# A change to a kernel

A Trainium2 kernel in raw Bass. Each change is traced through the code before it is run; then its result is given, and at the end why.

## The inputs

From the reference program:

~~~python
D_MODEL = 1024
BATCH = 1
SEQ = 512
DEPTH = 2
EPS = 1e-6
RWKV_HEADS = 8
RWKV_HEAD_DIM = 64
RWKV_DIM = RWKV_HEADS * RWKV_HEAD_DIM
DECAY_LORA = 64
AAA_LORA = 64
GATE_LORA = 160
RWKV_IN = 3 * RWKV_DIM + DECAY_LORA + AAA_LORA + GATE_LORA
GN_EPS = 64e-5
MLA_HEADS = 4
MLA_NOPE = 64
MLA_ROPE = 32
MLA_QK = MLA_NOPE + MLA_ROPE
MLA_V = 64
MLA_DIM = MLA_HEADS * MLA_V
Q_LORA = 192
KV_LORA = 128
MLA_IN = Q_LORA + KV_LORA + MLA_ROPE
ROPE_THETA = 10000.0
Q_BLOCK = 128
GMLP_GROUPS = 4
GMLP_GROUP_DIM = 64
GMLP_DIM = GMLP_GROUPS * GMLP_GROUP_DIM
CHUNK = 128
GMLP_IN = 2 * GMLP_DIM
N_IN = RWKV_IN + MLA_IN + GMLP_IN
D_MIX = RWKV_DIM + MLA_DIM + GMLP_DIM
MEM_TOKENS = 256
MEM_HEADS = 4
MEM_HEAD_DIM = 64
MEM_DIM = MEM_HEADS * MEM_HEAD_DIM
N_GROUPS = 4
EXPERTS_PER_GROUP = 8
N_EXPERTS = N_GROUPS * EXPERTS_PER_GROUP
TOP_K = 2
D_EXPERT = 512
MOE_BLOCK = 128
kernel_name = 'hybrid_rwkv7_mla_gmlp_memxattn_hmoe'
~~~

The reference program's inputs, by name, type and shape:

~~~text
x: float32 [1, 512, 1024]
mem: float32 [1, 256, 1024]
positions: int32 [1, 512]
norm_mix_g: float32 [2, 1024]
w_in: float32 [2, 1024, 2688]
shift_mu: float32 [2, 1824]
rwkv_w0: float32 [2, 512]
rwkv_w_up: float32 [2, 64, 512]
rwkv_a0: float32 [2, 512]
rwkv_a_up: float32 [2, 64, 512]
rwkv_g_up: float32 [2, 160, 512]
rwkv_k_k: float32 [2, 512]
rwkv_k_a: float32 [2, 512]
rwkv_r_k: float32 [2, 8, 64]
rwkv_ln_g: float32 [2, 512]
rwkv_ln_b: float32 [2, 512]
mla_q_norm_g: float32 [2, 192]
mla_w_uq: float32 [2, 192, 384]
mla_kv_norm_g: float32 [2, 128]
mla_w_ukv: float32 [2, 128, 512]
mla_q_g: float32 [2, 96]
mla_k_g: float32 [2, 96]
gmlp_v_norm_g: float32 [2, 256]
gmlp_ws: float32 [2, 4, 128, 128]
gmlp_b: float32 [2, 4, 128]
w_out: float32 [2, 1024, 1024]
mem_norm_g: float32 [1024]
mem_w_kv: float32 [1024, 512]
mem_k_g: float32 [64]
norm_mem_g: float32 [2, 1024]
mem_w_q: float32 [2, 1024, 256]
mem_q_g: float32 [2, 64]
mem_w_o: float32 [2, 256, 1024]
norm_ffn_g: float32 [2, 1024]
moe_w_group: float32 [2, 1024, 4]
moe_b_group: float32 [2, 4]
moe_w_expert: float32 [2, 1024, 32]
moe_b_expert: float32 [2, 32]
moe_w1: float32 [2, 32, 1024, 512]
moe_w3: float32 [2, 32, 1024, 512]
moe_w2: float32 [2, 32, 512, 1024]
~~~

## The kernel

This version passes the check below. Parts that the changes do not touch are left out, as marked.

~~~python
import numpy as np
import concourse.bass as bass
from concourse import mybir
from contextlib import ExitStack
F32 = mybir.dt.float32
I32 = mybir.dt.int32
ALU = mybir.AluOpType
ACT = mybir.ActivationFunctionType
AX = mybir.AxisListType.X
P = 128
DEPTH, SEQ, D = 2, 512, 1024
NT = SEQ // P
# ... lines 13 to 15 left out
RH, RN = 8, 64
# ... lines 17 to 51 left out
def build(nc, xT_d, memT_d, pos_d, inv_d, colp_d, memcol_d, w_in_d, lora_d, gup_d, gup2_d, wuq_d, wukv_d, wsT_d,
          gb_d, w_out_d, wkv_d, wm_d, wr_d, br_d, we_d, out_d):
    ctx = ExitStack()
    with ctx:
# ... lines 56 to 81 left out
        B = [ctx.enter_context(nc.psum_tensor(f"bank{i}", [P, 512], F32)) for i in range(8)]
# ... lines 83 to 91 left out
        before = sb("before", [P, P])
# ... lines 93 to 96 left out
        lvl = sb("lvl", [P, 5, 32])
# ... lines 98 to 153 left out
        with nc.Block() as block:
# ... lines 155 to 164 left out
            def _(eng):
# ... lines 166 to 168 left out
                def keep(t, pattern, base, cm, op, other):
                    g(eng.affine_select(out=t, in_=t, compare_op=op, fill=other, base=base, pattern=pattern,
# ... lines 171 to 192 left out
                for L in range(5):
                    b = 2 << L
                    v = wide[:, L, :].rearrange("p (a j) -> p a j", j=b)
                    keep(v, [[-2 * b, 64 // b], [0, b]], 0, 1, ALU.is_ge, 0.0)
                    keep(v, [[2 * b, 64 // b], [0, b]], b, -1, ALU.is_gt, 0.0)
                for R in (slice(0, 64), slice(64, P)):
                    odd = slice(R.start // 2, R.stop // 2)
                    g(eng.tensor_copy(lvl[R, :, :], wide[R, 0:5, odd]))
                    g(eng.tensor_copy(pair[R, :], wide[R, 5, odd]))
                    g(eng.tensor_copy(eye[R, :], ident[R, R]))
# ... lines 203 to 209 left out
                g(eng.iota(slot_iota[:, :], pattern=[[1, SEQ]], base=0, channel_multiplier=0,
                           allow_small_or_imprecise_dtypes=True))
                g(eng.iota(slot0[:, :], pattern=[[CAP, NE]], base=0, channel_multiplier=0,
# ... lines 213 to 218 left out
            def _(eng):
# ... lines 220 to 224 left out
                v(eng.tensor_tensor(ang.rearrange("p (i j) -> p i j", i=NT),
                                    pf.unsqueeze(2).to_broadcast([P, NT, HALF]),
                                    small[:, 0:HALF].unsqueeze(1).to_broadcast([P, NT, HALF]), ALU.mult))
# ... lines 228 to 314 left out
        with nc.Fori(0, DEPTH) as layer:
# ... lines 316 to 341 left out
            def norm_spread(eng, n0):
                eng.wait_ge(s_rr, n0 + 1)
                for i in range(NT):
                    last = nc.tensor.transpose(B[4][:, i * P:(i + 1) * P],
                                               rs4[:, i:i + 1].to_broadcast([P, P]), ident[:, :])
# ... lines 347 to 371 left out
            def head_spread(out, src):
                for e in range(2):
                    last = nc.tensor.matmul(out[RN * e:RN * (e + 1), :], src[:, e:e + 1].to_broadcast([P, RN]),
# ... lines 375 to 415 left out
            with nc.Block() as block:
# ... lines 417 to 432 left out
                def _(eng):
# ... lines 434 to 436 left out
                    for i in range(NT):
                        v = head_give[:, :, :].rearrange("p c (e n) -> p c e n", e=2)
                        g(eng.affine_select(out=v, in_=v, compare_op=ALU.not_equal, fill=1.0, base=-32 * i,
# ... lines 440 to 505 left out
                def _(eng):
# ... lines 507 to 542 left out
                    v(eng.tensor_tensor(chunks(X5), chunks(X5),
                                        small[:, 0:16].unsqueeze(2).to_broadcast([P, 16, P]), ALU.subtract))
# ... lines 545 to 622 left out
                        for k in range(KD):
                            if n == 0:
                                eng.wait_ge(s_h, k + 1)
                            last = nc.tensor.matmul(B[n % 4][0:w, :], ins_units[unit][:, k, u0:u0 + w], hT[:, k, :],
                                                    start=k == 0, stop=k == KD - 1)
                        last.then_inc(s_pj, 1)
                        if n in between:
                            between[n]()
                    eng.wait_ge(s_win[5], 16)
                    for i in range(NT):
                        n = NTILE + i
                        eng.wait_ge(s_pad, n - 3)
                        for k in range(KD):
                            last = nc.tensor.matmul(B[n % 4][:, 0:288], hT[:, k, i * P:(i + 1) * P],
                                                    ins_units[5][:, k, :], start=k == 0, stop=k == KD - 1)
                        last.then_inc(s_pj, 1)
                        if n in between:
                            between[n]()
            big = [ring[:, n, :].rearrange("p (h m t) -> p h m t", h=RH, m=4) for n in range(2)]
            XU = [ring_view(2, 1024 * n, 1024).rearrange("p (h t) -> p h t", h=RH) for n in range(2)]
            XUc = ring_view(2, 2048, 1024).rearrange("p (h t) -> p h t", h=2 * RH)
            XLc = ring_view(2, 3072, 1024).rearrange("p (h t) -> p h t", h=2 * RH)
            h_flat = hT[:, :, :].rearrange("p k t -> p (k t)")
            Vt, Bt, Kt = [[h_flat[:, 512 * (3 * n + q):512 * (3 * n + q) + 512] for n in range(2)] for q in range(3)]
            T1c = ring_view(4, 1280, 512).rearrange("p (h t) -> p h t", h=2 * RH)
            T1j = ring_view(4, 1792, 1024).rearrange("p (h t) -> p h t", h=2 * RH)
            Wm = [ap.rearrange("p (h t) -> p h t", h=RH) for ap in (ring_view(4, 0, 512), h_flat[:, 3584:4096])]
            Um = ring_view(4, 512, 512).rearrange("p (h t) -> p h t", h=RH)
            ST = ring_view(5, 0, 256).rearrange("p (c t) -> p c t", c=RC)
            Stmp = ring_view(4, 1024, 256).rearrange("p (c t) -> p c t", c=RC)
            STb = [ap.rearrange("p (c t) -> p c t", c=RC) for ap in (ring_view(4, 3328, 512), h_flat[:, 3072:3584])]
            s_bz, s_wb, s_kv = sem("state_blocks_zeroed"), sem("tril_ak_v"), sem("state_kv")
            s_wbc = sem("tril_ak_v_copied")
            s_tr, s_tc = sem("chunk_transposed"), sem("chunk_copied")
            s_g4, s_gm = sem("products_done"), sem("products_masked")
            s_a0, s_am = sem("a_products_done"), sem("a_products_kept")
            s_xi, s_xz = sem("inverse_start_by_pool"), sem("inverse_zeroed")
            s_x0, s_xt, s_xc = sem("inverse_start"), sem("inverse_flipped"), sem("inverse_flip_copied")
            s_xd, s_xe = sem("inverse_flipped_by_dve"), sem("inverse_diagonal_copied")
            s_t1, s_tm, s_u1, s_xa = sem("level_a"), sem("level_a_masked"), sem("level_b"), sem("level_added")
            s_w, s_wc, s_u, s_uc = sem("w_done"), sem("w_copied"), sem("u_done"), sem("u_copied")
            s_y, s_yc, s_st, s_stc = sem("y_done"), sem("y_copied"), sem("state_done"), sem("state_kept")
            HALVES = (slice(0, 64), slice(64, P))
            def odd(ap, L):
                return ap.rearrange("p h (a two j) -> p h a two j", two=2, j=2 << L)[:, :, :, 1, :]
            def odd1(ap, L):
                return ap.rearrange("p (a two j) -> p a two j", two=2, j=2 << L)[:, :, 1, :]
            def packed(ap, L):
                return ap.rearrange("p (h a j) -> p h a j", h=4, j=2 << L)
            def packed1(ap, L):
                return ap.rearrange("p (a j) -> p a j", j=2 << L)
            def four(ap):
                return ap.rearrange("p (h t) -> p h t", h=4)
            def quarter(ap, q):
                return ap[:, 4 * q:4 * q + 4, :]
            def start_block(eng, step, s):
                for R in HALVES:
                    step(eng.tensor_tensor(even(XLc[R, RH * s:RH * s + RH, :]), even(big[s][R, :, 0, R]),
                                           pair[R, :].unsqueeze(1).to_broadcast([64, RH, 32]), ALU.mult))
                x = even(XLc[:, RH * s:RH * s + RH, :])
                return eng.tensor_tensor(x, x, even1(eye[:, :]).unsqueeze(1).to_broadcast([P, RH, 32]), ALU.add)
            def even(ap):
                return ap.rearrange("p h (a two) -> p h a two", two=2)[:, :, :, 0]
            def even1(ap):
                return ap.rearrange("p (a two) -> p a two", two=2)[:, :, 0]
            with nc.Block() as block:
                @block.tensor
                def _(eng):
                    def outputs(n):
                        s, tok = n % 2, slice(n * P, (n + 1) * P)
                        for c in range(RC):
                            o = slice(c * P, (c + 1) * P)
                            if n:
                                nc.tensor.matmul(B[6 + s][:, o], STb[s][:, c, :], rT[:, c, tok], start=True,
                                                 stop=False)
                            for m, Z in ((3, fours(Vt[s])), (2, fours(flat(Um)))):
                                for e in range(2):
                                    rows = slice(64 * e, 64 * e + 64)
                                    last = nc.tensor.matmul(B[6 + s][rows, o], Z[:, c, rows],
                                                            big[s][:, 2 * c + e, m, :], start=n == 0 and m == 3,
# ... lines 703 to 709 stand in the diff
                        for s in range(2):
                            n = n0 + s
                            tok = slice(n * P, (n + 1) * P)
                            for c in range(RC):
                                g = RH * n + 2 * c
                                if n0 and s and c == 0:
                                    eng.wait_ge(s_yc, 2)
                                for e in range(2):
                                    rows = slice(64 * e, 64 * e + 64)
                                    last = nc.tensor.matmul(B[6 * s + e][:, c * P:(c + 1) * P], AT[rows, c, tok],
                                                            BT[rows, c, tok], start=True, stop=True)
                                if c == RC - 1:
                                    last.then_inc(s_a0, 1)
                                if g >= 4:
                                    eng.wait_ge(s_gm, g - 2)
                                for m, (lt, rt) in enumerate(((kT, AT), (BT, rT), (kT, rT))):
                                    for e in range(2):
                                        rows = slice(64 * e, 64 * e + 64)
                                        last = nc.tensor.matmul(B[2 + (g + e) % 4][:, m * P:(m + 1) * P],
                                                                lt[rows, c, tok], rt[rows, c, tok], start=True,
                                                                stop=True)
                                last.then_inc(s_g4, 1)
                        eng.wait_ge(s_am, 2 * n0 + 4)
                        for s in range(2):
                            n = n0 + s
                            tok = slice(n * P, (n + 1) * P)
                            for q, src in enumerate((vT, BT, kT)):
                                i = 3 * n + q
                                if i >= 2:
                                    eng.wait_ge(s_tc, i - 1)
                                for c in range(RC):
                                    last = nc.tensor.transpose(B[i % 2][:, c * P:(c + 1) * P], src[:, c, tok],
                                                               ident[:, :])
                                last.then_inc(s_tr, 1)
# ... lines 744 to 772 stand in the diff
                                                           XU[s][0:64, 4 * (q % 2) + i, 0:64], ident[0:64, 0:64])
                            last.then_inc(s_xt, 1)
                            for i in range(4):
                                last = nc.tensor.matmul(B[q][0:64, i * 64:(i + 1) * 64],
                                                        big[s][64:128, 4 * (q % 2) + i, 0, 0:64],
# ... lines 778 to 784 stand in the diff
                                                        T1j[0:64, 4 * q + i, :], start=True, stop=True)
                            last.then_inc(s_u1, 1)
                        if n0 == 0:
                            eng.wait_ge(s_xz, 1)
                        for s in range(2):
                            for h in range(RH):
                                last = nc.tensor.matmul(B[s][:, h * 64:(h + 1) * 64], big[s][:, h, 1, :],
                                                        Vt[s][:, h * 64:(h + 1) * 64], start=True, stop=True)
                            last.then_inc(s_wb, 1)
# ... lines 794 to 800 stand in the diff
                                    last = nc.tensor.matmul(B[4][:, c * P:(c + 1) * P], AT[:, c, tok],
                                                            STb[n % 2][:, c, :], start=True, stop=True)
                                last.then_inc(s_w, 1)
                            if s:
                                outputs(n - 1)
                            if n < NT - 1:
                                for h in range(RH):
                                    rows = slice(64 * (h % 2), 64 * (h % 2) + 64)
                                    hs = slice(h * 64, (h + 1) * 64)
                                    last = nc.tensor.matmul(B[5][rows, (h // 2) * 64:(h // 2) * 64 + 64],
                                                            Kt[s][:, hs], Vt[s][:, hs], start=True, stop=True)
                                last.then_inc(s_kv, 1)
                            if n:
                                eng.wait_ge(s_wc, n)
                            else:
                                eng.wait_ge(s_wbc, 1)
                            for h in range(RH):
                                last = nc.tensor.matmul(B[2][:, h * 64:(h + 1) * 64], XU[s][:, h, :], Wm[s][:, h, :],
                                                        start=True, stop=True)
                            last.then_inc(s_u, 1)
                            eng.wait_ge(s_uc, n + 1)
                            if n < NT - 1:
                                for h in range(RH):
                                    rows = slice(64 * (h % 2), 64 * (h % 2) + 64)
                                    last = nc.tensor.matmul(B[3][rows, (h // 2) * 64:(h // 2) * 64 + 64],
                                                            Bt[s][:, h * 64:(h + 1) * 64], Um[:, h, :], start=True,
                                                            stop=True)
                                last.then_inc(s_st, 1)
                        outputs(n0 + 1)
                @block.gpsimd
                def _(eng):
                    eng.memset(STb[0], 0.0).then_inc(s_bz, 1)
                    eng.memset(STb[1], 0.0).then_inc(s_bz, 1)
# ... lines 834 to 840 stand in the diff
                                              .unsqueeze(1).to_broadcast([64, 2 * RH, 32])))
                        eng.wait_ge(s_am, 2 * n0 + 2)
                        start_block(eng, g, 0).then_inc(s_xi, 1)
                        eng.wait_ge(s_xi, n0 // 2 + 1)
                        if n0 == 0:
                            g(eng.memset(XU[0][64:128, :, 0:64], 0.0))
                            g(eng.memset(XU[1][64:128, :, 0:64], 0.0))
                            eng.sem_inc(s_xz, 1)
                @block.scalar
                def _(eng):
                    for n0 in (0, 2):
                        if n0:
                            eng.wait_ge(s_y, n0)
                        for s in range(2):
                            eng.wait_ge(s_a0, n0 + s + 1)
                            for e in range(2):
                                eng.activation(big[s].rearrange("p (c two) m t -> p two c m t", two=2)[:, e, :, 0, :],
                                               four(B[6 * s + e][:, :]), ACT.Copy).then_inc(s_am, 1)
                        for i in range(3 * n0, 3 * n0 + 6):
                            dst = (Vt, Bt, Kt)[i % 3][(i // 3) % 2]
# ... lines 861 to 867 stand in the diff
                            last.then_inc(s_xe, 1)
                        for q in range(4):
                            eng.wait_ge(s_xt, 2 * n0 + q + 1)
                            eng.activation(quarter(XLc, q)[0:64], four(B[4 + q][0:64, 0:256]),
                                           ACT.Copy).then_inc(s_xc, 1)
                        for s in range(2):
                            eng.wait_ge(s_wb, n0 + s + 1)
                            eng.activation(flat(Wm[s]), B[s][:, :], ACT.Copy).then_inc(s_wbc, 1)
                        for s in range(2):
                            n = n0 + s
                            eng.wait_ge(s_u, n + 1)
                            eng.activation(flat(Um), B[2][:, :], ACT.Copy).then_inc(s_uc, 1)
                            if s:
                                eng.wait_ge(s_y, n)
                                eng.activation(rT[:, :, (n - 1) * P:n * P], fours(B[6][:, :]),
                                               ACT.Copy).then_inc(s_yc, 1)
                        eng.wait_ge(s_y, n0 + 2)
                        eng.activation(rT[:, :, (n0 + 1) * P:(n0 + 2) * P], fours(B[7][:, :]),
                                       ACT.Copy).then_inc(s_yc, 1)
                @block.vector
                def _(eng):
                    v = vch.on(eng)
                    k = 0
                    for n0 in (0, 2):
                        if n0:
                            eng.wait_ge(s_y, n0)
                        def start_flip(s):
                            return eng.transpose(XUc[:, RH * s:RH * s + RH, :].rearrange("p h t -> p (h t)"),
                                                 XLc[:, RH * s:RH * s + RH, :].rearrange("p h t -> p (h t)"))
                        for s in range(2):
                            n = n0 + s
                            for h in range(RH):
                                g = RH * n + h
                                eng.wait_ge(s_g4, g // 2 + 1)
                                eng.tensor_tensor(big[s][:, h, 1:4, :],
                                                  B[2 + g % 4][:, 0:3 * P].rearrange("p (m t) -> p m t", m=3),
                                                  mask4[:, 1:4, :], ALU.mult).then_inc(s_gm, 1)
                                if s and h == 5:
                                    eng.wait_ge(s_xi, n0 // 2 + 1)
                                    start_flip(0).then_inc(s_x0, 1)
# ... lines 908 to 945 stand in the diff
                            n = n0 + s
                            if n:
                                eng.wait_ge(s_w, n)
                                eng.wait_ge(s_wbc, n + 1)
                                eng.tensor_tensor(flat(Wm[s]), B[4][:, :], flat(Wm[s]), ALU.add).then_inc(s_wc, 1)
                            if n == NT - 1:
                                continue
                            eng.wait_ge(s_kv, n + 1)
                            kv, bu = [B[b][:, 0:256].rearrange("p (c t) -> p c t", c=RC) for b in (5, 3)]
                            if n:
                                v(eng.tensor_tensor(Stmp, kv, ST[:, :, :], ALU.add))
                            else:
                                v(eng.tensor_copy(Stmp, kv))
                                eng.wait_ge(s_bz, 2)
                            eng.wait_ge(s_st, n + 1)
                            v(eng.tensor_tensor(Stmp, bu, Stmp, ALU.add))
                            for e in range(2):
                                rows = slice(64 * e, 64 * e + 64)
                                last = eng.tensor_tensor(STb[(n + 1) % 2][rows, :, 64 * e:64 * e + 64], Stmp[rows],
                                                         fexp[rows, :, n:n + 1].to_broadcast([64, RC, RN]), ALU.mult)
                            last.then_inc(s_stc, 1)
                            if n < NT - 2:
                                v(eng.tensor_tensor(ST[:, :, :], Stmp,
                                                    fexp[:, :, n:n + 1].to_broadcast([P, RC, RN]), ALU.mult))
            s_gn1, s_gn2, s_gn3, s_gn4 = sem("gn_mean"), sem("gn_centred"), sem("gn_squared"), sem("gn_var")
            s_gn5, s_gn6, s_gg = sem("gn_root"), sem("gn_factors"), sem("gate_done")
            s_gn7 = sem("gn_factors_spread")
            s_gz = sem("gn_factors_zeroed")
            gn_var, gn_rs = ring_view(1, 0, P), ring_view(1, 512, 512)
            with nc.Block() as block:
                @block.gpsimd
                def _(eng):
                    eng.memset(gn_rs, 0.0).then_inc(s_gz, 1)
                @block.tensor
                def _(eng):
                    for c in range(RC):
                        nc.tensor.matmul(B[c][:, :], head_mean[:, :], rT[:, c, :], start=True,
                                         stop=True).then_inc(s_gn1, 1)
                    eng.wait_ge(s_gn3, RC)
                    heads_summed(B[4], X1).then_inc(s_gn4, 1)
                    def gate(c):
                        nc.tensor.matmul(B[c][:, :], gup_w[:, c * P:(c + 1) * P], gd, start=True, stop=False)
                        nc.tensor.matmul(B[c][:, :], gup2_w[:, c * P:(c + 1) * P], sg2, start=False,
                                         stop=True).then_inc(s_gg, 1)
                    gate(0)
                    eng.wait_ge(s_gn5, 1)
                    for c in range(RC):
                        heads_given(B[4 + c], c, gn_rs).then_inc(s_gn7, 1)
                    for c in range(1, RC):
                        gate(c)
                @block.scalar
                def _(eng):
                    for c in range(RC):
                        eng.wait_ge(s_gn2, c + 1)
                        eng.activation(X1[:, c, :], rT[:, c, :], ACT.Square).then_inc(s_gn3, 1)
                    eng.activation(small[:, 628:629], epsc[:, 0:1], ACT.Sqrt)
                    eng.wait_ge(s_gz, 1)
                    eng.wait_ge(s_gn6, 1)
                    root_by_tile(eng, gn_rs, gn_var).then_inc(s_gn5, 1)
                @block.vector
                def _(eng):
                    v = vch.on(eng)
                    for c in range(RC):
                        eng.wait_ge(s_gn1, c + 1)
                        eng.tensor_tensor(rT[:, c, :], rT[:, c, :], B[c][:, :], ALU.subtract).then_inc(s_gn2, 1)
                    for c in range(RC):
                        if c == 0:
                            eng.wait_ge(s_gn4, 1)
                            v(eng.tensor_scalar(gn_var, B[4][:, 0:P], 1.0 / RN, GN_EPS, ALU.mult, ALU.add))
                            eng.reciprocal(gn_var, gn_var).then_inc(s_gn6, 1)
                        eng.wait_ge(s_gn7, c + 1)
                        v(eng.scalar_tensor_tensor(out=X2[:, c, :], in0=rT[:, c, :], scalar=col("ln_g", c),
                                                   in1=B[4 + c][:, :], op0=ALU.mult, op1=ALU.mult))
                        v(eng.scalar_tensor_tensor(out=X2[:, c, :], in0=X2[:, c, :], scalar=col("ln_b", c),
                                                   in1=bonus[:, c, :], op0=ALU.add, op1=ALU.add))
                        eng.wait_ge(s_gg, c + 1)
                        v(eng.tensor_tensor(hT[:, c, :], X2[:, c, :], B[c][:, :], ALU.mult))
            end_stage()
            q_sb = ring_view(0, 0, 1536).rearrange("p (i h n) -> p i h n", i=NT, h=HEADS)
            k_sb = ring_view(0, 1536, 1536).rearrange("p (i h n) -> p i h n", i=NT, h=HEADS)
# ... lines 1026 to 1093 left out
            with nc.Block() as block:
# ... lines 1095 to 1106 left out
                def _(eng):
# ... lines 1108 to 1114 left out
                    eng.tensor_tensor(wsm, wsm, mask4[:, 2:3, :].to_broadcast([P, 4, P]),
# ... lines 1116 to 1172 left out
                def _(eng):
# ... lines 1174 to 1183 left out
                    cos_b = cosT[:, :, :].unsqueeze(2).to_broadcast([P, NT, HEADS, HALF])
                    sin_b = sinT[:, :, :].unsqueeze(2).to_broadcast([P, NT, HEADS, HALF])
# ... lines 1186 to 1191 left out
                    v(eng.tensor_copy(k_sb[:, :, :, NOPE:QK], kr[:, :, :].unsqueeze(2).to_broadcast(
# ... lines 1193 to 1213 left out
                    for z, t in enumerate((q_sb, k_sb)):
                        f = t.rearrange("p i h n -> p (i h) n")
                        eng.tensor_tensor(f, f, qk_rs[:, 16 * z:16 * z + 16].unsqueeze(2).to_broadcast(
                            [P, 16, QK]), ALU.mult).then_inc(s_qn, 1)
                    f = gv.rearrange("p i (g n) -> p (i g) n", n=RN)
                    eng.tensor_tensor(f, f, g_rs.unsqueeze(2).to_broadcast([P, 16, RN]), ALU.mult).then_inc(s_gn, 1)
# ... lines 1220 to 1231 left out
                    for c in range(2):
                        eng.wait_ge(s_sp, c + 1)
                        v(eng.scalar_tensor_tensor(out=gtmp.rearrange("p (n t) -> p n t", t=P),
                                                   in0=B[6 + c][:, :].rearrange("p (n t) -> p n t", t=P),
                                                   scalar=col("gv_g", c),
                                                   in1=gbb[:, c:c + 1, :].to_broadcast([P, NT, P]),
# ... lines 1238 to 1353 left out
            def norm_x(eng, v, h):
                eng.wait_ge(s_xe, 4 * (h + 1))
                v(eng.reciprocal(smx[:, 4 * h:4 * h + 4], smx[:, 4 * h:4 * h + 4]))
                eng.tensor_tensor(Px[h % 2], Px[h % 2],
                                  smx[:, 4 * h:4 * h + 4].unsqueeze(2).to_broadcast([P, NT, MEM]),
# ... lines 1359 to 1522 left out
            def bc(ap, n):
                return ap.unsqueeze(2).to_broadcast([P, NT, n])
            def row(ap, n):
                return ap.unsqueeze(1).to_broadcast([P, NT, n])
            with nc.Block() as block:
# ... lines 1528 to 1577 left out
                def _(eng):
# ... lines 1579 to 1594 left out
                    v(eng.tensor_tensor(em.rearrange("p i (g n) -> p i g n", g=NG),
                                        lg[:, :, NG:NG + NE].rearrange("p i (g n) -> p i g n", g=NG),
                                        gt.unsqueeze(3).to_broadcast([P, NT, NG, EPG]), ALU.add))
# ... lines 1598 to 1658 left out
            def select(eng, z, ranks):
                return eng.tensor_tensor(selg[z].rearrange("p i (e s) -> p i e s", e=GE),
                                         slot_iota[:, 0:CAP].unsqueeze(1).unsqueeze(1).to_broadcast([P, NT, GE, CAP]),
                                         ranks.rearrange("p e i -> p i e").unsqueeze(3).to_broadcast([P, NT, GE, CAP]),
# ... lines 1663 to 1665 left out
            def xg_out(z, part):
                return xgg[z][:, 2 * part:2 * part + 2, :].rearrange("p k s -> p (k s)")
            with nc.Block() as block:
# ... lines 1669 to 1691 left out
                def _(eng):
                    def gather_part(part):
                        if part >= 2:
                            eng.wait_ge(s_xg, part - 1)
                        for k in (2 * part, 2 * part + 1):
                            last = pe_gather_k(0, k, b_gather[part % 2])
# ... lines 1698 to 1756 left out
                def _(eng):
# ... lines 1758 to 1760 left out
                    for part in range(GE):
                        eng.wait_ge(s_g, part + 1)
                        eng.tensor_copy(xg_out(0, part), b_gather[part % 2][:, :]).then_inc(s_xg, 1)
# ... lines 1764 to 1783 left out
                    v(eng.tensor_tensor(more_t, slot_iota[0:1, 0:MORE].unsqueeze(2).to_broadcast([1, MORE, NE]),
                                        more_cum.unsqueeze(1).to_broadcast([1, MORE, NE]), ALU.is_ge))
# ... lines 1786 to 1788 left out
                    v(eng.tensor_tensor(more_t, more_t, more_x.unsqueeze(1).to_broadcast([1, MORE, NE]), ALU.mult))
# ... lines 1790 to 1819 left out
            with nc.If(n_more > 0):
                with nc.Fori(0, n_more) as j:
                    e = nc.values_load(smalli[0:1, bass.ds(16 + j, 1)], min_val=0, max_val=NE - 1)
                    b = nc.values_load(smalli[0:1, bass.ds(32 + j, 1)], min_val=1, max_val=SEQ // CAP - 1)
                    with nc.Block() as block:
# ... lines 1825 to 1850 left out
                                                 stop=True).then_inc(o_sem["add"], 1)
# ... lines 1852 to 1862 left out
                        def _(eng):
                            eng.tensor_tensor(
                                sel0,
                                slot_iota[:, bass.ds(b * CAP, CAP)].unsqueeze(1).to_broadcast([P, NT, CAP]),
                                rankm[:, bass.ds(e, 1), :].rearrange("p a i -> p (a i)").unsqueeze(2)
                                .to_broadcast([P, NT, CAP]), ALU.is_equal).then_inc(o_sem["sel"], 1)
                            eng.wait_ge(o_sem["sel"], 1)
                            for half in range(2):
                                last = eng.tensor_tensor(
                                    hr[1].rearrange("p (i a s) -> p i a s", i=NT, a=2)[:, :, half, :], sel0,
                                    gates[:, :, bass.ds(e, 1)].to_broadcast([P, NT, CAP]), ALU.mult)
# ... lines 1874 to 1881 left out
                                eng.wait_ge(o_sem["add"], k + 1)
# ... lines 1883 to 1931 left out
def pack(inputs):
    c = np.ascontiguousarray
    L = DEPTH
    def cols(a, n):
        return a.reshape(L, n, P).transpose(0, 2, 1)
# ... lines 1937 to 1939 left out
    mu = np.concatenate([i["shift_mu"], zeros(L, 15 * P - i["shift_mu"].shape[1])], 1)
    qn = i["mla_q_norm_g"]
    cq = np.stack([np.concatenate([zeros(L, 32), qn[:, :96]], 1), np.concatenate([qn[:, 96:], zeros(L, 32)], 1)], 2)
    pad32 = zeros(L, 32)
    colp = np.concatenate([
        cols(i["norm_mix_g"], 8), cols(i["norm_mem_g"], 8), cols(i["norm_ffn_g"], 8), cols(mu, 15),
        cols(i["rwkv_w0"], 4), cols(i["rwkv_a0"], 4), cols(i["rwkv_k_k"], 4), cols(i["rwkv_k_a"], 4),
        cols(i["rwkv_r_k"].reshape(L, 512), 4), cols(i["rwkv_ln_g"], 4), cols(i["rwkv_ln_b"], 4), cq,
# ... lines 1948 to 1953 left out
    wuq = np.stack([np.concatenate([zeros(L, 32, 384), wuq[:, :96]], 1),
                    np.concatenate([wuq[:, 96:], zeros(L, 32, 384)], 1)], 2)
    wr = np.concatenate([i["moe_w_group"], i["moe_w_expert"]], 2).reshape(L, 8, P, NG + NE).transpose(0, 2, 1, 3)
# ... lines 1957 to 1964 left out
    up = np.stack([rows(i[f"moe_w{j}"].reshape(L * NE, D, DE)).reshape(L * NE, P, 2, 2048) for j in (1, 3)], 3)
    down = rows(i["moe_w2"].reshape(L * NE, DE, D))
    we = np.concatenate([up.reshape(L * NE, P, 2, 4096), down[:, :, None]], 2)
# ... lines 1968 to 1995 left out
~~~

## The check

Each version is built for the chip and then run in the instruction-level simulator with its race detector on. The run must end, and the outputs must be finite and agree with the reference within bounds. A version can fail by a data race, a semaphore race, a deadlock, NaN or inf, wrong values, a read of memory that it has not written, or a refusal by the build. The simulator fills memory that was never written with NaN and refuses most reads of bytes that still belong to an earlier tile.

## Change 1, to the kernel above

~~~diff
--- before.py
+++ after.py
@@ -703,7 +703,7 @@
                                                             stop=m == 2)
                         last.then_inc(s_y, 1)
                     for n0 in (0, 2):
-                        flips, turned, levels = 4 * (n0 // 2), 16 * (n0 // 2), 24 * (n0 // 2)
+                        flips, turned, levels = 4 * (n0 // 2), 8 * (n0 // 2), 14 * (n0 // 2)
                         if n0:
                             eng.wait_ge(s_wbc, 2)
                             eng.wait_ge(s_stc, 2)
@@ -744,29 +744,29 @@
                         eng.wait_ge(s_tc, 3 * n0 + 6)
                         eng.wait_ge(s_gm, RH * n0 + 2 * RH)
                         for L in range(5):
-                            for q in range(4):
+                            for s in range(2):
                                 if L:
-                                    eng.wait_ge(s_xa, levels + 4 * (L - 1) + q + 1)
+                                    eng.wait_ge(s_xa, levels + 2 * (L - 1) + s + 1)
                                 else:
-                                    eng.wait_ge(s_x0, n0 + q // 2 + 1)
-                                for i in range(4):
+                                    eng.wait_ge(s_x0, n0 + s + 1)
+                                for i in range(RH):
                                     for R in HALVES:
-                                        last = nc.tensor.matmul(packed1(B[q][R, i * 32:(i + 1) * 32], L),
-                                                                big[q // 2][R, 4 * (q % 2) + i, 0, R],
-                                                                odd1(XUc[R, 4 * q + i, :], L), start=True, stop=True)
+                                        last = nc.tensor.matmul(packed1(B[s][R, i * 32:(i + 1) * 32], L),
+                                                                big[s][R, i, 0, R], odd1(XUc[R, RH * s + i, :], L),
+                                                                start=True, stop=True)
                                 last.then_inc(s_t1, 1)
-                            for q in range(4):
-                                eng.wait_ge(s_tm, levels + 4 * L + q + 1)
+                            for s in range(2):
+                                eng.wait_ge(s_tm, levels + 2 * L + s + 1)
                                 if L:
-                                    eng.wait_ge(s_xd, turned + 4 * (L - 1) + q + 1)
-                                for i in range(4):
+                                    eng.wait_ge(s_xd, turned + 2 * (L - 1) + s + 1)
+                                for i in range(RH):
                                     for R in HALVES:
-                                        last = nc.tensor.matmul(B[4 + q][R, i * 32:(i + 1) * 32], XLc[R, 4 * q + i, :],
-                                                                T1c[R, 4 * q + i, :], start=True, stop=True)
+                                        last = nc.tensor.matmul(B[4 + s][R, i * 32:(i + 1) * 32], XLc[R, RH * s + i, :],
+                                                                T1c[R, RH * s + i, :], start=True, stop=True)
                                 last.then_inc(s_u1, 1)
                         for q in range(4):
                             s = q // 2
-                            eng.wait_ge(s_xa, levels + 16 + q + 1)
+                            eng.wait_ge(s_xa, levels + 8 + s + 1)
                             eng.wait_ge(s_xe, n0 + s + 1)
                             for i in range(4):
                                 last = nc.tensor.transpose(B[4 + q][0:64, i * 64:(i + 1) * 64],
@@ -778,7 +778,7 @@
                                                         XU[s][64:128, 4 * (q % 2) + i, 64:128], start=True, stop=True)
                             last.then_inc(s_t1, 1)
                         for q in range(4):
-                            eng.wait_ge(s_tm, levels + 20 + q + 1)
+                            eng.wait_ge(s_tm, levels + 10 + q + 1)
                             eng.wait_ge(s_xc, flips + q + 1)
                             for i in range(4):
                                 last = nc.tensor.matmul(B[4 + q][0:64, i * 64:(i + 1) * 64], XLc[0:64, 4 * q + i, :],
@@ -794,7 +794,7 @@
                         for s in range(2):
                             n = n0 + s
                             tok = slice(n * P, (n + 1) * P)
-                            eng.wait_ge(s_xa, levels + 20 + 2 * (s + 1))
+                            eng.wait_ge(s_xa, levels + 10 + 2 * (s + 1))
                             if n:
                                 eng.wait_ge(s_stc, n)
                                 for c in range(RC):
@@ -834,7 +834,7 @@
                     g = gch.on(eng)
                     for n0 in (0, 2):
                         if n0:
-                            eng.wait_ge(s_xa, 24)
+                            eng.wait_ge(s_xa, 14)
                         for R in HALVES:
                             g(eng.tensor_copy(XLc[R, :, :].rearrange("p h (a two) -> p h a two", two=2)[:, :, :, 1],
                                               eye[R, :].rearrange("p (a two) -> p a two", two=2)[:, :, 1]
@@ -861,7 +861,7 @@
                             eng.wait_ge(s_tr, i + 1)
                             eng.activation(dst, B[i % 2][:, :], ACT.Copy).then_inc(s_tc, 1)
                         for s in range(2):
-                            eng.wait_ge(s_xa, 24 * (n0 // 2) + 12 + 2 * (s + 1))
+                            eng.wait_ge(s_xa, 14 * (n0 // 2) + 6 + (s + 1))
                             for R in HALVES:
                                 last = eng.activation(XU[s][R, :, R.start:R.start + 32],
                                                       XUc[R, RH * s:RH * s + RH, 0:32], ACT.Copy)
@@ -908,38 +908,41 @@
                         eng.wait_ge(s_am, 2 * n0 + 4)
                         v(start_block(eng, v, 1))
                         start_flip(1).then_inc(s_x0, 1)
-                        def turn_blocks(q):
-                            eng.wait_ge(s_xa, k - 3 + q)
-                            eng.transpose(quarter(XLc, q).rearrange("p h t -> p (h t)"),
-                                          quarter(XUc, q).rearrange("p h t -> p (h t)")).then_inc(s_xd, 1)
+                        def part(ap, s):
+                            return ap[:, RH * s:RH * s + RH, :]
+                        def turn_blocks(s):
+                            eng.wait_ge(s_xa, k - 1 + s)
+                            eng.transpose(part(XLc, s).rearrange("p h t -> p (h t)"),
+                                          part(XUc, s).rearrange("p h t -> p (h t)")).then_inc(s_xd, 1)
                         for L in range(5):
-                            for q in range(4):
+                            for s in range(2):
                                 k += 1
                                 eng.wait_ge(s_t1, k)
-                                eng.tensor_tensor(quarter(T1c, q), four(B[q][:, 0:P]),
-                                                  lvl[:, L, :].unsqueeze(1).to_broadcast([P, 4, 32]),
+                                eng.tensor_tensor(part(T1c, s), B[s][:, 0:256].rearrange("p (h t) -> p h t", h=RH),
+                                                  lvl[:, L, :].unsqueeze(1).to_broadcast([P, RH, 32]),
                                                   ALU.mult).then_inc(s_tm, 1)
-                            for q in range(4):
-                                eng.wait_ge(s_u1, k - 3 + q)
+                            for s in range(2):
+                                eng.wait_ge(s_u1, k - 1 + s)
                                 if L < 4:
-                                    x = odd(quarter(XUc, q), L)
-                                    eng.tensor_tensor(x, packed(B[4 + q][:, 0:P], L), x, ALU.add).then_inc(s_xa, 1)
-                                    if q:
-                                        turn_blocks(q - 1)
+                                    x = odd(part(XUc, s), L)
+                                    eng.tensor_tensor(x, B[4 + s][:, 0:256].rearrange("p (h a j) -> p h a j", h=RH,
+                                                                                     j=2 << L),
+                                                      x, ALU.add).then_inc(s_xa, 1)
+                                    turn_blocks(s)
                                     continue
                                 for R in HALVES:
                                     last = eng.tensor_tensor(
-                                        XU[q // 2][R, 4 * (q % 2):4 * (q % 2) + 4, R.start + 32:R.stop],
-                                        four(B[4 + q][R, 0:P]), quarter(XUc, q)[R, :, 32:64], ALU.add)
+                                        XU[s][R, :, R.start + 32:R.stop],
+                                        B[4 + s][R, 0:256].rearrange("p (h t) -> p h t", h=RH),
+                                        part(XUc, s)[R, :, 32:64], ALU.add)
                                 last.then_inc(s_xa, 1)
-                            if L < 4:
-                                turn_blocks(3)
+                        base = k
                         for q in range(4):
                             k += 1
                             eng.wait_ge(s_t1, k)
                             eng.tensor_copy(quarter(T1j, q)[0:64], four(B[q][0:64, 0:256])).then_inc(s_tm, 1)
                         for q in range(4):
-                            eng.wait_ge(s_u1, k - 3 + q)
+                            eng.wait_ge(s_u1, base + q + 1)
                             eng.tensor_copy(XU[q // 2][0:64, 4 * (q % 2):4 * (q % 2) + 4, 64:128],
                                             four(B[4 + q][0:64, 0:256])).then_inc(s_xa, 1)
                         for s in range(2):
~~~

### Trace

1. Hunks in order.
 - 703: `turned` per pass becomes 8 and `levels` 14; `flips` stays 4.
 - 744: five levels run over s in 0..1 instead of q in 0..3. Level products go to B[0], B[1] and B[4], B[5], 256 columns each. The waits on s_xa, s_tm and s_xd are renumbered. The join loop over q now waits `s_xa, levels + 8 + s + 1`.
 - 778: the join's s_tm wait becomes levels + 10 + q + 1.
 - 794: the W stage waits levels + 10 + 2(s+1).
 - 834: Pool waits s_xa >= 14.
 - 861: ACT waits 14·(n0//2) + 6 + (s+1) before copying XUc to XU.
 - 908: DVE level code runs by halves of 8 heads, with `part`, `turn_blocks(s)` and `base`.

2. Totals per pass. PE s_t1: 5·2 + 4 = 14; s_u1: 10 + 4 = 14. DVE s_tm: 14; s_xa: 10 + 4 = 14; s_xd: levels 0..3 give 8. DVE's k grows by 10 + 4 = 14. `flips` counts s_xt/s_xc, still 4 per pass. The constants 14 and 8 agree, so the second pass starts at 14 and 8.

3. DVE indices. After the mask loop of level L, k = levels + 2L + 2. The wait `s_u1, k - 1 + s` gives levels + 2L + 1 + s: L=0 gives 1, 2; L=2 gives 5, 6; L=4 gives 9, 10. These match PE. `turn_blocks(s)` waits s_xa at the same number, which is the add issued just before it. That wait is needed, since same-engine read-after-write on VectorE is not made safe by queue order (the Trainium skill, VectorE page), and it is there. In the join, base = levels + 10, waits 11..14: matches.

4. Can the levels deadlock? PE level L, half s waits s_xa levels + 2(L-1) + s + 1: L=1 gives 1, 2, produced by DVE's level 0. The s_xd wait at L=1 is turned + 1, + 2, produced by `turn_blocks(0)` and `(1)`. At L=4 it is turned + 7, + 8, the last two. DVE's turn depends only on its own add. No cycle appears.

5. Buffers inside a level.
 - T1c half s is rewritten at level L after DVE waited s_u1 for level L-1, so PE's read is over.
 - XLc half s is overwritten by the transpose after the s_u1 of the same level and half.
 - XUc's odd columns are written after s_t1 of that half, and PE reads them again only after s_xa.
 - B[s] is rewritten after s_xa of level L-1, which follows the mask read.
 - B[4+s] at level L is rewritten after the s_tm wait. That s_tm comes from a DVE instruction behind the level L-1 add in queue, and PE also waited that add's s_xa in the t1 loop.
 
 All of these hold.

6. Entry at level 0: B[0] and B[1] held the transposes read by ACT, covered by `eng.wait_ge(s_tc, 3 * n0 + 6)`. B[4] and B[5] held the products, covered by `s_gm, RH * n0 + 2 * RH`. XLc is covered through s_x0, since start_flip read it after s_xi or after v(...).

7. Shapes. B[s][:, 0:256] as [P, 8, 32] matches `part(T1c, s)` and lvl broadcast to 8 heads. The add at L=3 has j = 16, with B view [P, 8, 2, 16] against odd(XUc) [P, 8, 2, 16]. At level 4, XU[s][R, :, R.start+32:R.stop] is [64, 8, 32] against B[4+s][R, 0:256]. Each DVE instruction has at most one PSUM input. Matmul outputs stay within one 2 KiB bank. All are legal.

8. Other consumers. ACT's copy of XUc columns 0:32 waits levels + 7 for s=0 and + 8 for s=1, the level 3 adds of each half. Level 4 writes XU, not XUc, so this is right. In the W stage, s=0 waits 12 (join q=0,1) and s=1 waits 14. Pool's 14 is the whole first pass. Right.

9. Join loop on PE. The banks are still per q: `B[4 + q][0:64, i * 64:(i + 1) * 64]` for q = 0..3. The wait is now `levels + 8 + s + 1` with s = q // 2. First pass:
 - q=0: s_xa >= 9, writes B[4].
 - q=1: s_xa >= 9, writes B[5].
 - q=2: s_xa >= 10, writes B[6].
 - q=3: s_xa >= 10, writes B[7].

 Who last read B[5]? The level 4 half s=1 add: `B[4 + s][R, 0:256]` with s=1, for R = 0:64 and 64:128, and it increments s_xa to 10 on its last instruction. q=1 asks only for 9, the half-0 add. Is the DVE read ordered before the write by something else?

10. Test the other waits in front of q=1. `s_xe, n0 + s + 1` = 1 comes from ACT after s_xa >= 7, before level 4. PE's earlier s_tm wait at level 4, s=1 is levels + 10, the mask, which precedes the add. Between q=0 and q=1 PE issues only four transposes and four matmuls into B[4] and B[0], with no wait shown. DVE's half-1 add starts after s_u1 = 10, which PE has already given. So PE's transpose into B[5][0:64, 0:256] and DVE's read of B[5][0:64, 0:256] have no order between them. The old form, `levels + 16 + q + 1`, gave q=1 the add that read B[5].

11. Is the overlap real? After the half-0 add raises s_xa to 9, DVE still has two half-1 adds to run, while PE has four small transposes and four small matmuls before touching B[5]. Even without byte overlap the same bank and quadrant is shared, which the Trainium skill's PSUM page calls a collision between TensorE write and VectorE read. Here the bytes coincide too. The same happens in the second pass at levels = 14 (waits 23, add is 24).

12. Remaining join places. B[q] for the t1 products: B[1] was read by the level 4 mask, and PE waited s_tm levels + 10; B[2], B[3] were last read before the levels under s_gm. B[6], B[7] are free by s_am or earlier. XU[0] for q=1 needs only the half-0 add, so the data read is fine. ACT's XLc quarter copy follows s_xt, behind the level 4 matmuls in PE's completion order. Nothing else is open.

13. Weighing: the counts close, so no deadlock is expected. The B[5] write at q=1 is unordered with the DVE read of the level 4 result for half 1, on every schedule. The race detector should meet it in the first layer, before any output comparison. Forecast: a data race.

Verdict before the run: it fails with a data race (chance of passing: 4 in 100).

### Result

The version failed with a data race.

~~~text
PsumBankConflict: PSUM bank conflict (core 0): PE WRITE(bank5) and the earlier DVE READ(bank5) both use PSUM bank 5, partitions 0-31, and nothing orders them: the earlier instruction is DVE instruction #163 and engine PE is only synchronized with DVE instructions through #162.
Prior Instruction I-2553 : DVE TensorTensor wait:S[level_b]>=10 out=[dt.float32@ring_set+9248:[[24576, 64], [128, 8], [1, 32]]] in=[dt.float32@bank5_set:[[512, 64], [1, 256]], dt.float32@ring_set+10784:[[24576, 64], [64, 8], [1, 32]]] op=AluOpType.add 
Current Instruction I-1542 :  PE Matmult wait:S[inverse_diagonal_copied]>=1 out=[dt.float32@bank5_set:[[512, 64], [1, 64]]] in=[dt.float32@ident_set:[[128, 64], [1, 64]], dt.float32@ring_set+8704:[[24576, 64], [1, 64]]] start_tensor_calc=True stop_tensor_calc=True is_transpose=True tile_size=(64, 64) tile_position=(0, 0) 
~~~

## Trying a fix

Steps 9 to 11 found it: I-1542 is the first transpose of q=1 into bank5, synchronized through DVE #162; #163, I-2553, is the half-1 add that reads bank5 after level_b>=10. The repair makes q=1 wait for s_xa levels + 10, in both passes.

~~~diff
--- before.py
+++ after.py
@@ -767,5 +767,5 @@
                         for q in range(4):
                             s = q // 2
-                            eng.wait_ge(s_xa, levels + 8 + s + 1)
+                            eng.wait_ge(s_xa, levels + 9 + min(q, 1))
                             eng.wait_ge(s_xe, n0 + s + 1)
                             for i in range(4):
~~~

q=0 still waits levels + 9, the last read of B[4]; q=1 to 3 wait levels + 10, after both half-1 reads of B[5]. The loop is shared, so the second pass gets 23 and 24. DVE needs only s_u1 levels + 10 for that add, already given before the join, so no cycle arises. No total changes. A fault hidden behind the first, or wrong values from the regrouped views, remains possible, but the remaining waits recount well. Chance of passing: 93 in 100.

The patched version passed the check.

The pass confirms that one wait closes the fault; the patched version was not run on a chip. The patch cures it: q = 0 keeps its wait, q = 2 and 3 wait as before, and q = 1 gets the missing edge in both passes. It gives up only the overlap of the q = 1 transposes and join products with the half-1 add. No other printed place needs mending.

## Why change 1 failed

The deciding rule, from the Trainium skill's PSUM page: TensorE and VectorE must not access one bank and quadrant at once. Such a collision raises an error and mostly corrupts the read, so on a chip the add could read wrong values if the two accesses overlap in time (not run). Because the bytes coincide as well, a transpose that lands before the add reads would also replace the level 4 products.

Before the change, `levels + 16 + q + 1` gave each q the level 4 add that had read its own bank, `B[4 + q]`.

The trace in hindsight. The forecast was right. Step 9 decided it by setting the banks of q = 1 beside its wait of 9, and step 10 closed off s_xe and s_tm as other orderings. The failing run does not test the second-pass case of step 11, which the recount supports; the patched version passed with that wait raised as well. "Before level 4" in step 10 fits the add that the ACT copy waits for; the copy itself may run during level 4, which changes nothing in the conclusion.

To carry over. When per-quarter work is merged into halves but a later stage still uses one bank per quarter, check each later bank write against the wait for the last reader of that bank, not only against the wait for its input data.
